# A change to a kernel

A Trainium2 kernel in Tile. Each change is traced through the code before it is run; then its result is given, and at the end why.

## The inputs

From the reference program:

~~~python
D_MODEL = 1024
BATCH = 1
SEQ = 1024
DEPTH = 1
SSM_D_INNER = D_MODEL
SSM_HEAD_DIM = 64
SSM_HEADS = SSM_D_INNER // SSM_HEAD_DIM
SSM_GROUPS = 4
SSM_STATE = 128
SSM_CONV = 4
SSM_CHUNK = 128
SSM_CONV_DIM = SSM_D_INNER + 2 * SSM_GROUPS * SSM_STATE
ATT_D = D_MODEL
ATT_HEAD_DIM = 64
ATT_HEADS = ATT_D // ATT_HEAD_DIM
ATT_BLOCK = 128
RMS_EPS = 1e-6
IN_SPLITS = (SSM_D_INNER, SSM_CONV_DIM, SSM_HEADS, ATT_D, ATT_D, ATT_D, ATT_HEADS, ATT_D, D_MODEL, D_MODEL)
IN_COLS = SSM_D_INNER + SSM_CONV_DIM + SSM_HEADS + 4 * ATT_D + ATT_HEADS + 2 * D_MODEL
kernel_name = 'hybrid_ssd_fox_gated_merge'
_drawn_inputs = setup_inputs
def setup_inputs(seed: int = 0) -> dict:
    key = jax.random.key(seed)
    ks = jax.random.split(key, 16)
    f32 = jnp.float32
    nl = DEPTH
    nrm = jax.random.normal
    x = nrm(ks[0], (BATCH, SEQ, D_MODEL), f32)
    pre_norm_g = 1.0 + 0.05 * nrm(ks[1], (nl, D_MODEL), f32)
    w_in = nrm(ks[2], (nl, D_MODEL, IN_COLS), f32) * D_MODEL ** -0.5
    conv_w = nrm(ks[3], (nl, SSM_CONV, SSM_CONV_DIM), f32) * SSM_CONV ** -0.5
    conv_b = 0.02 * nrm(ks[4], (nl, SSM_CONV_DIM), f32)
    dt0 = jnp.exp(jax.random.uniform(ks[5], (nl, SSM_HEADS), f32, minval=math.log(1e-3), maxval=math.log(1e-1)))
    dt_bias = dt0 + jnp.log(-jnp.expm1(-dt0))
    a_log = jnp.log(jax.random.uniform(ks[6], (nl, SSM_HEADS), f32, minval=1.0, maxval=16.0))
    d_skip = 1.0 + 0.1 * nrm(ks[7], (nl, SSM_HEADS), f32)
    ssm_norm_g = 1.0 + 0.05 * nrm(ks[8], (nl, SSM_D_INNER), f32)
    fgate_b = jax.random.uniform(ks[9], (nl, ATT_HEADS), f32, minval=1.0, maxval=4.0)
    w_branch_ssm = nrm(ks[10], (nl, SSM_D_INNER, D_MODEL), f32) * SSM_D_INNER ** -0.5
    w_branch_att = nrm(ks[11], (nl, ATT_D, D_MODEL), f32) * ATT_D ** -0.5
    w_out = nrm(ks[12], (nl, D_MODEL, D_MODEL), f32) * D_MODEL ** -0.5
    post_norm_g = 1.0 + 0.05 * nrm(ks[13], (nl, D_MODEL), f32)
    return {'x': x, 'pre_norm_g': pre_norm_g, 'w_in': w_in, 'conv_w': conv_w, 'conv_b': conv_b,
            'dt_bias': dt_bias, 'a_log': a_log, 'd_skip': d_skip, 'ssm_norm_g': ssm_norm_g,
            'fgate_b': fgate_b, 'w_branch_ssm': w_branch_ssm, 'w_branch_att': w_branch_att,
            'w_out': w_out, 'post_norm_g': post_norm_g}
def setup_inputs(seed=0):
    import zlib
    import numpy as np
    out = dict(_drawn_inputs(seed))
    spreads = {}
    factors = {'conv_b': 2.977}
    for name, (base, spread) in spreads.items():
        noise = np.random.default_rng([zlib.crc32(name.encode()), seed]).standard_normal(out[name].shape)
        drawn = base * np.exp(spread * noise) if base else spread * noise
        out[name] = __import__('jax').numpy.asarray(drawn.astype(out[name].dtype))
    for name, factor in factors.items():
        out[name] = (out[name] * factor).astype(out[name].dtype)
    return out
~~~

## The kernel

This version passes the check below. Parts that the changes do not touch are left out, as marked.

~~~python
import itertools
from contextlib import ExitStack
import concourse.bass as bass
from concourse import mybir
from concourse._compat import with_exitstack
from concourse.masks import make_identity
F32 = mybir.dt.float32
F32R = mybir.dt.float32r
BF16 = mybir.dt.bfloat16
AF = mybir.ActivationFunctionType
ALU = mybir.AluOpType
AX = mybir.AxisListType
PSUM = bass.MemoryType.PSUM
P = 128
T = 1024
D = 1024
NK = D // P
KH = NK // 2
NT = T // P
HALF = 512
NG = 4
HEADS = 16
EPS = 1e-6
NEG = -1.0e30
# ... lines 25 to 44 left out
def _interleave(main, main_cost, fill, fill_cost):
    done = [0.0, 0.0]
    gens = [main, fill]
    cost = [main_cost, max(fill_cost, 1e-9)]
    live = [True, True]
    while any(live):
        w = 0 if done[0] / cost[0] <= done[1] / cost[1] else 1
        if not live[w]:
            w = 1 - w
        try:
            done[w] += next(gens[w])
        except StopIteration:
            live[w] = False
            done[w] = 1e9
def _chain(*gens):
    for g in gens:
        yield from g
def _run(gen):
    for _ in gen:
        pass
def half(ch):
    return slice(ch * HALF, (ch + 1) * HALF)
@with_exitstack
def hybrid_layer(ctx: ExitStack, tc, a, out):
    nc = tc.nc
    const = ctx.enter_context(tc.tile_pool(name="const", bufs=1))
    gp = ctx.enter_context(tc.tile_pool(name="gp", bufs=4))
    ident = const.tile([P, P], F32, name="ident")
    make_identity(nc, ident)
    onesr = const.tile([P, P], F32R, name="onesr")
    ones = onesr.bitcast(F32)
    nc.vector.memset(ones, 1.0)
    tri = const.tile([P, P], F32, name="tri")
    nc.gpsimd.affine_select(tri, ones, [[1, P]], ALU.is_ge, 0.0, base=0, channel_multiplier=-1)
    stri = const.tile([P, P], F32, name="stri")
# ... lines 80 to 84 left out
    preg = cst[:, 80:88]
    ng = cst[:, 88:96]
    dsk = cst[:, 96:104]
    alog = cst[:, 104:120]
    bdf = cst[0:32, 120:121]
    epst = const.tile([P, 1], F32, name="epst")
    nc.vector.memset(epst, EPS)
    warm = const.tile([P, 1], F32, name="warm")
    nc.scalar.activation(warm, epst, AF.Sqrt)
# ... lines 94 to 100 stand in the diff
    gs_dram = tc.dram_tile([NK, P, T], F32, name="gs_dram")
    ga_dram = tc.dram_tile([NK, P, T], F32, name="ga_dram")
    qh_dram = tc.dram_tile([NK, P, T], F32, name="qh_dram")
    ql_dram = tc.dram_tile([NK, P, T], F32, name="ql_dram")
    kh_dram = tc.dram_tile([NK, P, T], F32, name="kh_dram")
    kl_dram = tc.dram_tile([NK, P, T], F32, name="kl_dram")
    v_dram = tc.dram_tile([NK, P, NT, P], F32, name="v_dram")
    ys_dram = tc.dram_tile([NK, P, T], F32, name="ys_dram")
    ya_dram = tc.dram_tile([NK, P, T], F32, name="ya_dram")
# ... lines 110 to 120 stand in the diff
    xp = phase_a.enter_context(tc.tile_pool(name="xp", bufs=1))
    XOPS = ("b11", "b21", "-b22", "t1", "-t2", "t3", "t4")
    xop = {
        n: tuple(xp.tile([P, KH, HALF], F32R, name=f"x{i}{part}") for part in "hl") for i, n in enumerate(XOPS)
    }
    def column_halves(key):
        if key[0] == "v":
            quad, j = divmod(key[1], 2)
            return [a["wv"][quad, h][:, :, j * P : (j + 1) * P] for h in range(2)]
        u = a["wu"][_UNIT[key]]
        return [u[:, 0:KH, :], u[:, KH:NK, :]]
    class Pair:
# ... lines 133 to 135 left out
        def load(self, names):
            for n in names:
                t = wp.tile([P, KH, P], F32, tag="raw", bufs=6, name="raw")
                nc.sync.dma_start(t, column_halves(self.keys[int(n[1]) - 1])[int(n[2]) - 1])
                self.raw[n] = t
# ... lines 141 to 146 left out
            t = wp.tile([P, KH, P], F32, tag="sum", bufs=2, name="sum")
# ... lines 148 to 181 left out
        def give(self, unit, ch, ps, s=None, how=None):
# ... lines 183 to 242 left out
        def through(self, pair):
            last = max(n for n, (p, _) in enumerate(self.steps) if p is pair)
            while self.at <= last:
                self.step()
                yield 2.75
    def tanh_gate(dram, i):
        t = {}
        def dst(ch):
            t[ch] = small()
            return t[ch]
        def post(ch):
            nc.scalar.activation(t[ch], t[ch], AF.Tanh, scale=0.5)
            nc.sync.dma_start(dram[i, :, half(ch)], t[ch])
        return dst, post
    def silu_gate(dram, i):
        t = {}
        def dst(ch):
            t[ch] = small()
            return t[ch]
        def post(ch):
            th = small()
            nc.scalar.activation(th, t[ch], AF.Tanh, scale=0.5)
            nc.vector.scalar_tensor_tensor(th, th, 1.0, t[ch], ALU.add, ALU.mult)
            nc.sync.dma_start(dram[i, :, half(ch)], th)
        return dst, post
    def parts(hdram, ldram, i, scale):
        t = {}
        def dst(ch):
            t[ch] = small()
            return t[ch]
        def post(ch):
            hi = small()
            nc.scalar.activation(hi.bitcast(F32R), t[ch], AF.Copy, scale=scale)
            nc.vector.scalar_tensor_tensor(t[ch].bitcast(F32R), t[ch], scale, hi, ALU.mult, ALU.subtract)
# ... lines 277 to 290 stand in the diff
        df = [prop.tile([32, HALF], F32, name=f"df{n}") for n in range(2)]
        def tiles_of(hf):
            tiles = []
            for j in range(4):
                t = hf * 4 + j
                xt = pro.tile([P, D], F32, tag="xt", bufs=4, name="xt")
                nc.sync.dma_start(xt, a["x"][t * P : (t + 1) * P, :])
                sqt = pro.tile([P, D], BF16, tag="sqt", bufs=1, name="sqt")
                nc.scalar.activation(sqt, xt, AF.Square, accum_out=ss[:, t : t + 1])
                nc.scalar.activation(rstd[:, t : t + 1], ss[:, t : t + 1], AF.Sqrt, bias=epst, scale=1.0 / D)
# ... lines 301 to 304 left out
        def turned(tiles, k):
            pt = prop.tile([P, HALF], F32, tag="pt", bufs=2, name="pt")
# ... lines 307 to 309 left out
        def put(name, j, src, sign=1.0):
# ... lines 311 to 316 left out
        tiles = tiles_of(0)
# ... lines 318 to 322 left out
        tiles = tiles_of(1)
        for j in range(KH):
            hi2 = []
            for k in (j, j + KH):
                pt = turned(tiles, k)
# ... lines 328 to 332 left out
            t1 = small()
            nc.vector.tensor_tensor(t1, b12, b11, ALU.subtract)
            put("t1", j, t1)
            t2 = small()
            nc.vector.tensor_tensor(t2, b22, t1, ALU.subtract)
            put("-t2", j, t2, -1.0)
            t3 = small()
            nc.vector.tensor_tensor(t3, b22, b12, ALU.subtract)
            put("t3", j, t3)
# ... lines 342 to 430 stand in the diff
                if "u" not in st:
                    st["u"] = sp.tile([P, T + 4], F32, tag="u", bufs=2, name="u")
                    nc.vector.memset(st["u"][:, 0:3], 0.0)
                return st["u"][:, 3 + ch * HALF : 3 + (ch + 1) * HALF]
            def chunk(ch):
                if name not in groups[g]:
                    tag = name[0:2] if name[0] == "x" else name
                    groups[g][name] = sp.tile([P, T], F32, tag=tag, bufs=2 if name[0] == "x" else 1, name=name)
                d = groups[g][name][:, half(ch)]
                u, o = st["u"], ch * HALF
                nc.scalar.activation(
                    d, u[:, o + 3 : o + 3 + HALF], AF.Identity, scale=cw[:, tile_idx, 3:4],
                    bias=cb[:, tile_idx : tile_idx + 1],
# ... lines 444 to 464 left out
                tr = pp.tile([P, HALF], F32, tag="tr", bufs=2, name="tr_v")
# ... lines 466 to 471 left out
        def ssd(g):
            xs, bt, ct = [groups[g][f"xs{j}"] for j in range(2)], groups[g]["bt"], groups[g]["ct"]
# ... lines 474 to 476 left out
            for c in range(NT):
                cs = slice(c * P, (c + 1) * P)
                csb = sp.tile([P, 4, P], F32, tag="csb", bufs=2, name="csb")
                nc.sync.dma_start(csb, cs_dram[hs, cs].unsqueeze(0).to_broadcast([P, 4, P]))
                tr = pp.tile([P, HALF], F32, tag="tr", bufs=2, name="tr")
                nc.tensor.transpose(tr[:, 0:P], xs[0][:, cs], ident)
                nc.tensor.transpose(tr[:, P : 2 * P], xs[1][:, cs], ident)
                xdt = sp.tile([P, 4, 64], F32, tag="xdt", bufs=2, name="xdt")
                nc.vector.tensor_tensor(
                    xdt, tr[:, 0 : 2 * P].rearrange("p (h d) -> p h d", h=4),
                    dtn[:, c, hs].unsqueeze(2).to_broadcast([P, 4, 64]), ALU.mult,
                )
                nc.tensor.matmul(tr[:, 3 * P :], bt[:, cs], ct[:, cs], start=True, stop=True)
                cbm = sp.tile([P, P], F32, tag="cbm", bufs=2, name="cbm")
# ... lines 491 to 501 stand in the diff
                    nc.scalar.activation(ce, csb, AF.Exp)
                    nc.gpsimd.tensor_tensor(ce, ce, ct[:, cs].unsqueeze(1).to_broadcast([P, 4, P]), ALU.mult)
                if c < NT - 1:
                    nc.tensor.transpose(tr[:, 2 * P : 3 * P], bt[:, cs], ident)
                    bn = sp.tile([P, P], F32, tag="bn", bufs=2, name="bn")
                    nc.scalar.activation(bn, tr[:, 2 * P : 3 * P], AF.Copy)
                    xe = sp.tile([P, 4, 64], F32, tag="xe", bufs=1, name="xe")
                    nc.gpsimd.tensor_tensor(
                        xe, xdt, tend[:, c, hs].unsqueeze(2).to_broadcast([P, 4, 64]), ALU.mult
                    )
                    st = pp.tile([P, 4, 64], F32, tag="st", bufs=1, name="st")
# ... lines 513 to 546 left out
        def gate_and_norm(g):
            xs = [groups[g][f"xs{j}"] for j in range(2)]
            for ch in range(2):
                sl = half(ch)
                sq = []
                for j in range(2):
                    z = small()
                    nc.sync.dma_start(z, zg_dram[2 * g + j, :, sl])
                    nc.vector.tensor_tensor(xs[j][:, sl], xs[j][:, sl], z, ALU.mult)
                    nc.scalar.activation(z, xs[j][:, sl], AF.Square)
                    sq.append(z)
                nc.vector.tensor_tensor(sq[0], sq[0], sq[1], ALU.add)
# ... lines 559 to 577 stand in the diff
        for g in range(NG):
            inputs.append((
                Pair((("b", g), ("c", g)), (conv(g, "bt", 8 + g), conv(g, "ct", 12 + g))),
                Pair(
                    (("x", 2 * g), ("x", 2 * g + 1)),
                    tuple(conv(g, f"xs{j}", 2 * g + j) for j in range(2)),
                ),
# ... lines 585 to 779 stand in the diff
            def evac(ch, sl, ps, i=i):
                msr = small("msr")
                nc.sync.dma_start(msr, ms_dram[i, :, sl])
                m = small("m")
                nc.sync.dma_start(m, ga_dram[i, :, sl])
                nc.vector.scalar_tensor_tensor(m, m, 1.0, ps, ALU.add, ALU.mult)
                nc.vector.tensor_tensor(m, m, msr, ALU.add)
# ... lines 787 to 794 stand in the diff
        wol = fp.tile([P, NK - 3, D], F32R, name="wol")
        for k in range(3, NK):
            raw = wq.tile([P, D], F32, tag="raw", name="raw")
            nc.sync.dma_start(raw, a["wo"][k * P : (k + 1) * P, :])
            nc.scalar.activation(woh[:, k - 3, :], raw, AF.Copy)
            nc.vector.tensor_tensor(wol[:, k - 3, :], raw, woh[:, k - 3, :], ALU.subtract)
            wo.append((woh[:, k - 3, :], wol[:, k - 3, :]))
        postg = fp.tile([P, D], F32, name="postg")
        nc.gpsimd.dma_start(postg, a["postg"])
        def out_mm(po, t, k, chs=(0, 1)):
            tsl = slice(t * P, (t + 1) * P)
            wh, wl = wo[k]
            for ch in chs:
                sl = half(ch)
# ... lines 809 to 816 left out
            sq = fp.tile([P, HALF], F32, tag="sq", bufs=2, name="sq")
# ... lines 818 to 885 left out
~~~

## The check

Each version is built for the chip and then run in the instruction-level simulator with its race detector on. The run must end, and the outputs must be finite and agree with the reference within bounds. A version can fail by a data race, a semaphore race, a deadlock, NaN or inf, wrong values, a read of memory that it has not written, or a refusal by the build. The simulator fills memory that was never written with NaN and refuses most reads of bytes that still belong to an earlier tile. Tile gives a tile its slot at its first write; tiles of one tag take their slots in the order in which the code first writes them, while other ready work may be reordered; a deadlock over slots is found when the kernel is built.

## Change 1, to the kernel above

~~~diff
--- before.py
+++ after.py
@@ -94,7 +94,10 @@
     eps4 = const.tile([P, 1], F32, name="eps4")
     nc.vector.memset(eps4, 4.0 * EPS)
     nc.vector.tensor_scalar(cst[:, 0:80], cst[:, 0:80], 0.5, None, ALU.mult)
-    f_dram = tc.dram_tile([HEADS, 2, T], F32, name="f_dram")
+    f_dram = tc.dram_tile([HEADS, T], F32, name="f_dram")
+    st_dram = tc.dram_tile([NK, 4, T], F32, name="st_dram")
+    r_dram = tc.dram_tile([NG, T], F32, name="r_dram")
+    rr_dram = tc.dram_tile([NG, T], F32, name="rr_dram")
     cs_dram = tc.dram_tile([HEADS, T], F32, name="cs_dram")
     zg_dram = tc.dram_tile([NK, P, T], F32, name="zg_dram")
     za_dram = tc.dram_tile([NK, P, T], F32, name="za_dram")
@@ -110,11 +113,7 @@
     ms_dram = tc.dram_tile([NK, P, T], F32, name="ms_dram")
     def small(name="th"):
         return gp.tile([P, HALF], F32, tag="th", name=name)
-    dtn = const.tile([P, NT, 32], F32, name="dtn")
-    da = const.tile([P, NT, HEADS], F32, name="da")
-    tend = const.tile([P, NT, HEADS], F32, name="tend")
-    cdec = const.tile([P, NT, HEADS], F32, name="cdec")
-    cscol = const.tile([P, NT, HEADS], F32, name="cscol")
+    nfcol = const.tile([P, NT, HEADS], F32, name="nfcol")
     phase_a = ExitStack()
     wp = phase_a.enter_context(tc.tile_pool(name="wp", bufs=1))
     pj = phase_a.enter_context(tc.tile_pool(name="pj", bufs=1, space=PSUM))
@@ -277,14 +276,11 @@
             nc.sync.dma_start(hdram[i, :, half(ch)], hi)
             nc.sync.dma_start(ldram[i, :, half(ch)], t[ch])
         return dst, post
-    df_scope = ExitStack()
-    dfp = df_scope.enter_context(tc.tile_pool(name="dfp", bufs=1, reuse_waits="tile"))
-    wdf = dfp.tile([P, NK, 32], F32, name="wdf")
-    nc.sync.dma_start(wdf, a["wdf"])
-    dft = dfp.tile([32, T], F32, name="dft")
-    with tc.tile_pool(name="pro", bufs=1, reuse_waits="tile") as pro, tc.tile_pool(
-        name="prop", bufs=1, space=PSUM, reuse_waits="tile"
+    with tc.tile_pool(name="pro", bufs=1, reuse_waits="tile", side="right") as pro, tc.tile_pool(
+        name="prop", bufs=1, space=PSUM, reuse_waits="tile", side="right"
     ) as prop:
+        wdf = pro.tile([P, NK, 32], F32, name="wdf")
+        nc.scalar.dma_start(wdf, a["wdf"])
         ss = pro.tile([P, NT], F32, name="ss")
         rstd = pro.tile([P, NT], F32, name="rstd")
         low = pro.tile([P, NK, HALF], F32, name="low")
@@ -342,89 +338,101 @@
             nc.vector.tensor_tensor(t2, t2, b21, ALU.subtract)
             put("t4", j, t2)
             put("-b22", j, b22, -1.0)
+        dft = [small("dft") for n in range(2)]
         for n in range(2):
-            nc.scalar.activation(dft[:, half(n)], df[n], AF.Identity, bias=bdf)
-    def dt_and_f(pool, pp):
-        fc = pool.tile([HEADS, T], F32, name="fc")
-        fr = pool.tile([HEADS, 2, T], F32, name="fr")
-        csr = pool.tile([HEADS, T], F32, name="csr")
-        u = pool.tile([P, NT, 32], F32, name="u")
-        zz = pool.tile([P, NT, 32], F32, name="zz")
-        z2 = pool.tile([P, NT, 32], F32, name="z2")
-        w_ea = pool.tile([P, 256 + HEADS], F32, name="w_ea")
-        w = w_ea[:, 0:256].rearrange("p (c h) -> p c h", c=NT)
-        ea = w_ea[:, 256:]
-        nc.vector.tensor_scalar(ea, alog, -1.0, None, ALU.mult)
-        pt = pp.tile([P, HALF], F32, tag="tr", bufs=2, name="pt_df")
-        for c in range(NT):
-            nc.tensor.transpose(pt[:, c * 32 : (c + 1) * 32], dft[:, c * P : (c + 1) * P], ident[0:32, 0:32])
-        nc.vector.tensor_copy(u, pt[:, 0 : NT * 32].rearrange("p (c h) -> p c h", c=NT))
-        nc.vector.scalar_tensor_tensor(w, u, -1.0, u, ALU.mult, ALU.max)
-        nc.scalar.activation(w_ea, w_ea, AF.Exp, scale=-1.0)
-        nc.vector.tensor_scalar(zz, w, 2.0, None, ALU.add)
-        nc.vector.reciprocal(zz, zz)
-        nc.vector.tensor_tensor(zz, zz, w, ALU.mult)
-        nc.vector.tensor_tensor(z2, zz, zz, ALU.mult)
-        nc.vector.tensor_scalar(w, z2, 1.0 / 17.0, 1.0 / 15.0, ALU.mult, ALU.add)
-        for n in (13, 11, 9, 7, 5, 3, 1):
-            nc.vector.tensor_tensor(w, w, z2, ALU.mult)
-            nc.vector.tensor_scalar(w, w, 1.0 / n, None, ALU.add)
-        nc.vector.tensor_tensor(w, w, zz, ALU.mult)
-        nc.vector.tensor_scalar(z2[:, :, 0:16], u[:, :, 0:16], 0.0, None, ALU.max)
-        nc.vector.tensor_scalar(z2[:, :, 16:32], u[:, :, 16:32], 0.0, None, ALU.min)
-        nc.vector.scalar_tensor_tensor(
-            dtn[:, :, 0:16], w[:, :, 0:16], 2.0, z2[:, :, 0:16], ALU.mult, ALU.add
-        )
-        nc.vector.scalar_tensor_tensor(
-            dtn[:, :, 16:32], w[:, :, 16:32], -2.0, z2[:, :, 16:32], ALU.mult, ALU.add
-        )
-        nc.vector.scalar_tensor_tensor(
-            da, dtn[:, :, 0:16], -1.0, ea.unsqueeze(1).to_broadcast([P, NT, HEADS]), ALU.mult, ALU.mult
-        )
-        daf = da.rearrange("p c h -> p (c h)")
-        pe_ = pp.tile([P, HALF], F32, tag="tr", bufs=2, name="pt_te")
-        nc.tensor.matmul(pe_[:, 0:P], stri, daf, start=True, stop=True)
-        nc.tensor.matmul(pe_[:, P : 2 * P], ones, daf, start=True, stop=True)
-        nc.tensor.matmul(pe_[:, 2 * P : 3 * P], tri, daf, start=True, stop=True)
-        nc.scalar.activation(tend, pe_[:, 0:P].rearrange("p (c h) -> p c h", c=NT), AF.Exp)
-        nc.scalar.activation(cdec, pe_[:, P : 2 * P].rearrange("p (c h) -> p c h", c=NT), AF.Exp)
-        nc.scalar.activation(cscol, pe_[:, 2 * P : 3 * P].rearrange("p (c h) -> p c h", c=NT), AF.Copy)
-        for ch in range(2):
-            pc = pp.tile([P, HALF], F32, tag="tr", bufs=2, name="pt_cs")
-            for j in range(4):
-                nc.tensor.matmul(pc[0:HEADS, j * P : (j + 1) * P], da[:, ch * 4 + j, :], tri, start=True, stop=True)
-            nc.scalar.activation(csr[:, half(ch)], pc[0:HEADS, :], AF.Copy)
-        nc.sync.dma_start(cs_dram, csr)
-        for ch in range(2):
-            pf = pp.tile([P, HALF], F32, tag="tr", bufs=2, name="pt_f")
-            for j in range(4):
-                c = ch * 4 + j
-                nc.tensor.matmul(
-                    pf[0:HEADS, j * P : (j + 1) * P], dtn[:, c, 16:32], tri, start=True, stop=True
+            nc.scalar.activation(dft[n][0:32, :], df[n], AF.Identity, bias=bdf)
+    with tc.tile_pool(name="ssm", bufs=1, reuse_waits="tile", side="right") as sp, tc.tile_pool(
+        name="ssmp", bufs=1, space=PSUM, reuse_waits="tile", side="right"
+    ) as pp:
+        dtn = sp.tile([P, NT, 32], F32, name="dtn")
+        da = sp.tile([P, NT, HEADS], F32, name="da")
+        tend = sp.tile([P, NT, HEADS], F32, name="tend")
+        cdec = sp.tile([P, NT, HEADS], F32, name="cdec")
+        cscol = sp.tile([P, NT, HEADS], F32, name="cscol")
+        groups = [{} for _ in range(NG)]
+        def dt_and_f(pool):
+            fc = pool.tile([P, T], F32, tag="xs", bufs=2, name="fc")[0:HEADS, :]
+            csr = pool.tile([P, T], F32, tag="xs", bufs=2, name="csr")[0:HEADS, :]
+            pair = [
+                pool.tile([P, 4, P], F32, tag="csb", bufs=2, name="t").rearrange("p a b -> p (a b)") for _ in range(2)
+            ]
+            u, zz, z2, w = (
+                pair[n][:, o : o + 256].rearrange("p (c h) -> p c h", c=NT) for n in range(2) for o in (0, 256)
+            )
+            ea = pool.tile([P, HEADS], F32, name="ea")
+            nc.scalar.activation(ea, alog, AF.Exp)
+            pt = pp.tile([P, HALF], F32, tag="tr", bufs=2, name="pt_df")
+            for c in range(NT):
+                nc.tensor.transpose(
+                    pt[:, c * 32 : (c + 1) * 32], dft[c // 4][0:32, (c % 4) * P : (c % 4 + 1) * P], ident[0:32, 0:32]
                 )
-            for j in range(4):
-                c = ch * 4 + j
-                if c == 0:
-                    nc.vector.tensor_copy(fc[:, 0:P], pf[0:HEADS, 0:P])
-                else:
-                    nc.vector.tensor_scalar(
-                        fc[:, c * P : (c + 1) * P], pf[0:HEADS, j * P : (j + 1) * P],
-                        fc[:, c * P - 1 : c * P], None, ALU.add,
+            nc.vector.tensor_copy(u, pt[:, 0 : NT * 32].rearrange("p (c h) -> p c h", c=NT))
+            yield 1.0
+            nc.vector.scalar_tensor_tensor(w, u, -1.0, u, ALU.mult, ALU.max)
+            nc.scalar.activation(w, w, AF.Exp, scale=-1.0)
+            nc.vector.tensor_scalar(zz, w, 2.0, None, ALU.add)
+            nc.vector.reciprocal(zz, zz)
+            nc.vector.tensor_tensor(zz, zz, w, ALU.mult)
+            nc.vector.tensor_tensor(z2, zz, zz, ALU.mult)
+            yield 3.0
+            nc.vector.tensor_scalar(w, z2, 1.0 / 17.0, 1.0 / 15.0, ALU.mult, ALU.add)
+            for n in (13, 11, 9, 7, 5, 3, 1):
+                nc.vector.tensor_tensor(w, w, z2, ALU.mult)
+                nc.vector.tensor_scalar(w, w, 1.0 / n, None, ALU.add)
+            nc.vector.tensor_tensor(w, w, zz, ALU.mult)
+            yield 3.0
+            nc.vector.tensor_scalar(z2[:, :, 0:16], u[:, :, 0:16], 0.0, None, ALU.max)
+            nc.vector.tensor_scalar(z2[:, :, 16:32], u[:, :, 16:32], 0.0, None, ALU.min)
+            nc.vector.scalar_tensor_tensor(
+                dtn[:, :, 0:16], w[:, :, 0:16], 2.0, z2[:, :, 0:16], ALU.mult, ALU.add
+            )
+            nc.vector.scalar_tensor_tensor(
+                dtn[:, :, 16:32], w[:, :, 16:32], -2.0, z2[:, :, 16:32], ALU.mult, ALU.add
+            )
+            nc.vector.scalar_tensor_tensor(
+                da, dtn[:, :, 0:16], -1.0, ea.unsqueeze(1).to_broadcast([P, NT, HEADS]), ALU.mult, ALU.mult
+            )
+            yield 3.0
+            daf = da.rearrange("p c h -> p (c h)")
+            pe_ = pp.tile([P, HALF], F32, tag="tr", bufs=2, name="pt_te")
+            nc.tensor.matmul(pe_[:, 0:P], stri, daf, start=True, stop=True)
+            nc.tensor.matmul(pe_[:, P : 2 * P], ones, daf, start=True, stop=True)
+            nc.tensor.matmul(pe_[:, 2 * P : 3 * P], tri, daf, start=True, stop=True)
+            nc.scalar.activation(tend, pe_[:, 0:P].rearrange("p (c h) -> p c h", c=NT), AF.Exp)
+            nc.scalar.activation(cdec, pe_[:, P : 2 * P].rearrange("p (c h) -> p c h", c=NT), AF.Exp)
+            nc.scalar.activation(cscol, pe_[:, 2 * P : 3 * P].rearrange("p (c h) -> p c h", c=NT), AF.Copy)
+            for ch in range(2):
+                pc = pp.tile([P, HALF], F32, tag="tr", bufs=2, name="pt_cs")
+                for j in range(4):
+                    nc.tensor.matmul(pc[0:HEADS, j * P : (j + 1) * P], da[:, ch * 4 + j, :], tri, start=True, stop=True)
+                nc.scalar.activation(csr[:, half(ch)], pc[0:HEADS, :], AF.Copy)
+                yield 3.0
+            nc.sync.dma_start(cs_dram, csr)
+            for ch in range(2):
+                pf = pp.tile([P, HALF], F32, tag="tr", bufs=2, name="pt_f")
+                for j in range(4):
+                    c = ch * 4 + j
+                    nc.tensor.matmul(
+                        pf[0:HEADS, j * P : (j + 1) * P], dtn[:, c, 16:32], tri, start=True, stop=True
                     )
-        nc.vector.tensor_scalar(fr[:, 0, :].bitcast(F32R), fc, -1.0, None, ALU.mult)
-        nc.vector.scalar_tensor_tensor(
-            fr[:, 1, :].bitcast(F32R), fc, -1.0, fr[:, 0, :], ALU.mult, ALU.subtract
-        )
-        nc.sync.dma_start(f_dram, fr)
-    with tc.tile_pool(name="dtp", bufs=1, reuse_waits="tile") as dtp, tc.tile_pool(
-        name="dtpp", bufs=1, space=PSUM, reuse_waits="tile"
-    ) as dtpp:
-        dt_and_f(dtp, dtpp)
-    df_scope.close()
-    with tc.tile_pool(name="ssm", bufs=1, reuse_waits="tile") as sp, tc.tile_pool(
-        name="ssmp", bufs=1, space=PSUM, reuse_waits="tile"
-    ) as pp:
-        groups = [{} for _ in range(NG)]
+                for j in range(4):
+                    c = ch * 4 + j
+                    if c == 0:
+                        nc.vector.tensor_scalar(fc[:, 0:P], pf[0:HEADS, 0:P], -1.0, None, ALU.mult)
+                    else:
+                        nc.vector.tensor_scalar(
+                            fc[:, c * P : (c + 1) * P], pf[0:HEADS, j * P : (j + 1) * P],
+                            -1.0, fc[:, c * P - 1 : c * P], ALU.mult, ALU.add,
+                        )
+                yield 3.0
+            nc.sync.dma_start(f_dram, fc)
+            pt = pp.tile([P, HALF], F32, tag="tr", bufs=2, name="pt_nf")
+            for c in range(NT):
+                nc.tensor.transpose(
+                    pt[:, c * HEADS : (c + 1) * HEADS], fc[:, c * P : (c + 1) * P], ident[0:HEADS, 0:HEADS]
+                )
+            nc.scalar.activation(nfcol, pt[:, 0 : NT * HEADS].rearrange("p (c h) -> p c h", c=NT), AF.Copy)
+            yield 1.0
         def conv(g, name, tile_idx):
             st = {"have": set()}
             def dst(ch):
@@ -491,11 +499,10 @@
                 nc.vector.tensor_tensor(cbm, tr[:, 3 * P :], tri, ALU.mult)
                 m4 = sp.tile([P, 4, P], F32, tag="m4", bufs=2, name="m4")
                 for h in range(4):
-                    nc.vector.tensor_scalar(
-                        m4[:, h, :], csb[:, h, :], cscol[:, c, 4 * g + h : 4 * g + h + 1], 0.0,
-                        ALU.subtract, ALU.min,
+                    nc.scalar.activation(
+                        m4[:, h, :], csb[:, h, :], AF.Relu, scale=-1.0, bias=cscol[:, c, 4 * g + h : 4 * g + h + 1]
                     )
-                nc.scalar.activation(m4, m4, AF.Exp)
+                nc.scalar.activation(m4, m4, AF.Exp, scale=-1.0)
                 nc.vector.tensor_tensor(m4, m4, cbm.unsqueeze(1).to_broadcast([P, 4, P]), ALU.mult)
                 if c > 0:
                     ce = sp.tile([P, 4, P], F32, tag="ce", bufs=1, name="ce")
@@ -559,19 +566,31 @@
                 sqp = wp.tile([P, 2, KH, P], F32R, tag="wop", bufs=4, name="sqp").rearrange("p a b c -> p a (b c)")
                 nc.scalar.activation(sqp[:, 0, :], sq[0], AF.Copy)
                 nc.vector.tensor_tensor(sqp[:, 1, :], sq[0], sqp[:, 0, :], ALU.subtract)
+                yield 2.0
                 pv = pp.tile([P, HALF], F32, tag="tr", bufs=2, name="pv")
                 for j in range(2):
                     nc.tensor.matmul(pv, onesr, sqp[:, j, :], start=(j == 0), stop=(j == 1))
-                r = sq[1]
-                nc.scalar.activation(r, pv, AF.Sqrt, bias=eps4, scale=1.0 / 256.0)
-                nc.vector.reciprocal(r, r)
+                row = sq[1][0:1, :]
+                nc.scalar.activation(row, pv[0:1, :], AF.Identity, bias=eps4[0:1, :], scale=1.0 / 256.0)
+                nc.sync.dma_start(r_dram[g : g + 1, sl], row)
+            rc = sp.tile([P, NT], F32, tag="rc", bufs=1, name="rc")
+            nc.sync.dma_start(rc, r_dram[g].rearrange("(b p) -> p b", p=P))
+            yield 2.0
+            nc.scalar.activation(rc, rc, AF.Sqrt)
+            nc.vector.reciprocal(rc, rc)
+            nc.sync.dma_start(rr_dram[g].rearrange("(b p) -> p b", p=P), rc)
+            yield 2.0
+            for ch in range(2):
+                sl = half(ch)
+                r = small()
+                nc.sync.dma_start(r, rr_dram[g : g + 1, sl].to_broadcast([P, HALF]))
                 for j in range(2):
                     i = 2 * g + j
-                    y = sq[0] if j else small()
                     nc.vector.scalar_tensor_tensor(
-                        y, xs[j][:, sl], ng[:, i : i + 1], r, ALU.mult, ALU.mult
+                        xs[j][:, sl], xs[j][:, sl], ng[:, i : i + 1], r, ALU.mult, ALU.mult
                     )
-                    nc.sync.dma_start(ys_dram[i, :, sl], y)
+                    nc.sync.dma_start(ys_dram[i, :, sl], xs[j][:, sl])
+                yield 1.0
         def both(kind, i, handler):
             return Pair(((kind, 2 * i), (kind, 2 * i + 1)), (handler(2 * i), handler(2 * i + 1)))
         inputs, fills = [], []
@@ -585,195 +604,176 @@
             ))
             fills.append([
                 both("z", g, lambda i: silu_gate(zg_dram, i)),
-                both("gs", g, lambda i: tanh_gate(gs_dram, i)),
-                both("v", g, values),
                 both("q", g, lambda i: parts(qh_dram, ql_dram, i, 0.125)),
                 both("k", g, lambda i: parts(kh_dram, kl_dram, i, 1.0)),
-                both("ga", g, lambda i: tanh_gate(ga_dram, i)),
-                both("za", g, lambda i: silu_gate(za_dram, i)),
+                both("v", g, values),
             ])
-        stream = Stream([p for g in range(NG) for p in (*inputs[g], *fills[g])])
+        late = [both("za", g, lambda i: silu_gate(za_dram, i)) for g in range(4)]
+        late += [both("gs", g, lambda i: tanh_gate(gs_dram, i)) for g in range(4)]
+        late += [both("ga", g, lambda i: tanh_gate(ga_dram, i)) for g in range(4)]
+        stream = Stream([p for g in range(NG) for p in (*inputs[g], *fills[g])] + late)
+        norm = dt_and_f(sp)
+        next(norm)
+        _run(stream.through(inputs[0][0]))
         for g in range(NG):
-            _run(stream.through(inputs[g][1]))
-            _run(stream.through(fills[g][0]))
-            rest = 7 * (len(fills[g]) - (2 if g == NG - 1 else 1))
-            _interleave(ssd(g), 24.0, stream.through(fills[g][-2 if g == NG - 1 else -1]), 2.75 * rest)
-            gate_and_norm(g)
-        _run(stream.through(fills[-1][-1]))
-    phase_a.close()
-    wq = ctx.enter_context(tc.tile_pool(name="wq", bufs=2))
-    pmm = ctx.enter_context(tc.tile_pool(name="pmm", bufs=2, space=PSUM))
-    def load_split(src, shape):
-        raw = wq.tile(shape, F32, tag="raw", name="raw")
-        nc.sync.dma_start(raw, src)
-        wh = wq.tile(shape, F32R, tag="wh", bufs=3, name="wh")
-        nc.scalar.activation(wh, raw, AF.Copy)
-        wl = wq.tile(shape, F32R, tag="wl", bufs=3, name="wl")
-        nc.vector.tensor_tensor(wl, raw, wh, ALU.subtract)
-        return wh, wl
-    def product(src, xh, xl, evac):
-        wh, wl = load_split(src, [P, NK, P])
-        for ch in range(2):
-            sl = half(ch)
-            ps = pmm.tile([P, HALF], F32, tag="mm", name="ps_in")
-            for k in range(NK):
-                nc.tensor.matmul(ps, wh[:, k, :], xh[k][:, sl], start=(k == 0), stop=False)
-                nc.tensor.matmul(ps, wh[:, k, :], xl[k][:, sl], start=False, stop=False)
-                nc.tensor.matmul(ps, wl[:, k, :], xh[k][:, sl], start=False, stop=(k == NK - 1))
-            evac(ch, sl, ps)
-            yield 5.2
-    def split_rows(pool, dram, name):
-        yh = [pool.tile([P, T], F32R, name=f"{name}h{i}") for i in range(NK)]
-        yl = [pool.tile([P, T], F32R, name=f"{name}l{i}") for i in range(NK)]
-        for i in range(NK):
-            raw = wq.tile([P, T], F32, tag="raw", name="raw_y")
-            nc.sync.dma_start(raw, dram[i])
-            nc.scalar.activation(yh[i], raw, AF.Copy)
-            nc.vector.tensor_tensor(yl[i], raw, yh[i], ALU.subtract)
-        return yh, yl
-    brs = ExitStack()
-    bs = brs.enter_context(tc.tile_pool(name="brs", bufs=1, reuse_waits="tile", side="right"))
-    ysh, ysl = split_rows(bs, ys_dram, "ys")
-    def ssm_product(i):
-        def evac(ch, sl, ps):
-            g = small()
-            nc.sync.dma_start(g, gs_dram[i, :, sl])
-            nc.vector.scalar_tensor_tensor(g, g, 1.0, ps, ALU.add, ALU.mult)
-            nc.sync.dma_start(ms_dram[i, :, sl], g)
-        return product(a["wbs"][i], ysh, ysl, evac)
-    with tc.tile_pool(name="att", bufs=1, reuse_waits="tile") as ap, tc.tile_pool(
-        name="attp", bufs=1, space=PSUM, reuse_waits="tile"
+            _interleave(norm, 10.0, stream.through(fills[g][0]), 2 * 19.25)
+            _interleave(ssd(g), 24.0, stream.through(fills[g][3]), 3 * 19.25)
+            norm = gate_and_norm(g)
+        _interleave(norm, 10.0, stream.through(late[0]), 19.25)
+    with tc.tile_pool(name="att", bufs=1, reuse_waits="tile", side="right") as ap, tc.tile_pool(
+        name="attp", bufs=1, space=PSUM, reuse_waits="tile", side="right"
     ) as pp:
-        sets = []
-        for ch, n in ((0, 0), (0, 1), (1, 0)):
-            s = {
-                name: [ap.tile([P, HALF], F32R, name=f"{name}{e}_{ch}{n}") for e in range(2)]
-                for name in ("qa", "ka", "qb", "kb")
-            }
-            nc.vector.memset(s["qb"][1][0:64, :].bitcast(F32), 0.0)
-            nc.gpsimd.memset(s["kb"][1][0:64, :].bitcast(F32), 0.0)
-            nc.vector.memset(s["qb"][0][64:66, :].bitcast(F32), 1.0)
-            nc.vector.memset(s["qb"][1][0:2, :].bitcast(F32), 1.0)
-            sets.append(s)
-        identb = ap.tile([P, P], BF16, name="identb")
-        nc.vector.tensor_copy(identb, ident)
-        maskb = ap.tile([P, P], BF16, name="maskb")
-        mtmp = small("mtmp")
-        nc.vector.tensor_scalar(mtmp[:, 0:P], stri, 0.0, None, ALU.mult)
-        nc.gpsimd.affine_select(
-            mtmp[:, 0:P], mtmp[:, 0:P], [[-1, P]], ALU.is_ge, NEG, base=0, channel_multiplier=1
-        )
-        nc.vector.tensor_copy(maskb, mtmp[:, 0:P])
-        def operands(hp, ch):
-            return sets[hp % 2] if ch == 0 else sets[2]
-        def load(hp, ch):
-            s = operands(hp, ch)
-            sl = half(ch)
+        nmr = ap.tile([P, T], F32R, name="nmr")
+        nc.vector.memset(nmr.bitcast(F32), 0.0)
+        def att_heads(hp):
+            qk = {}
+            for n, dram in (("qh", qh_dram), ("kh", kh_dram), ("ql", ql_dram), ("kl", kl_dram)):
+                qk[n] = ap.tile([P, T], F32R, tag=n, name=n)
+                nc.sync.dma_start(qk[n].bitcast(F32), dram[hp])
+            fb = []
             for e in range(2):
-                r = slice(64 * e, 64 * e + 64)
-                o = slice(64 * (1 - e), 64 * (1 - e) + 64)
-                r0 = 64 * (1 - e)
-                nc.sync.dma_start(s["ka"][e][r, :].bitcast(F32), kh_dram[hp, r, sl])
-                nc.sync.dma_start(s["ka"][e][o, :].bitcast(F32), kh_dram[hp, r, sl])
-                nc.sync.dma_start(s["kb"][e][r, :].bitcast(F32), kl_dram[hp, r, sl])
-                nc.sync.dma_start(s["kb"][e][r0 : r0 + 2, :].bitcast(F32), f_dram[2 * hp + e, :, sl])
-                nc.sync.dma_start(s["qa"][e][r, :].bitcast(F32), qh_dram[hp, r, sl])
-                nc.sync.dma_start(s["qa"][e][o, :].bitcast(F32), ql_dram[hp, r, sl])
-                nc.sync.dma_start(s["qb"][e][r, :].bitcast(F32), qh_dram[hp, r, sl])
-        vs = {}
-        def load_v(hp):
-            vs[hp] = ap.tile([P, NT, P], F32, tag="v", bufs=2, name="v")
-            nc.sync.dma_start(vs[hp], v_dram[hp])
-        def att_heads(hp):
-            v = vs.pop(hp)
-            av = None
+                fb.append(ap.tile([P, T], F32, tag="w", bufs=2, name="fb"))
+                nc.sync.dma_start(fb[e], f_dram[2 * hp + e : 2 * hp + e + 1, :].to_broadcast([P, T]))
+            stat = ap.tile([P, 2, 2, NT], F32R, tag="stat", bufs=2, name="stat")
+            statf = stat.bitcast(F32)
+            rows = [slice(64 * e, 64 * e + 64) for e in range(2)]
             for i in range(NT - 1, -1, -1):
-                isl = slice(i % 4 * P, (i % 4 + 1) * P)
-                q = operands(hp, i // 4)
+                isl = slice(i * P, (i + 1) * P)
                 n = (i + 1) * P
-                spans = [(0, n)] if n <= HALF else [(0, HALF), (HALF, n)]
-                pts = []
+                mx = ap.tile([P, 2], F32, tag="mx", bufs=4, name="mx")
+                sf = [ap.tile([P, T], F32, tag="p", bufs=4, name="sf") for e in range(2)]
                 for e in range(2):
-                    kk = slice(0, 66) if e == 0 else slice(0, 128)
-                    nm = ap.tile([P, 3], F32, tag="nm", bufs=4, name="nm")
-                    sm = ap.tile([P, 2], F32, tag="sm", bufs=4, name="sm")
-                    ss_ = []
-                    for j, (c0, c1) in enumerate(spans):
-                        s = pp.tile([P, HALF], F32, tag="s", bufs=3, name="s")
-                        ss_.append(s)
-                        w = c1 - c0
-                        last = c1 == n
-                        k = operands(hp, j)
-                        nc.tensor.matmul(s[:, 0:w], q["qa"][e][:, isl], k["ka"][e][:, 0:w], start=True, stop=False)
+                    nc.gpsimd.affine_select(
+                        fb[e][:, isl], fb[e][:, isl], [[-1, P]], ALU.is_ge, NEG, base=0, channel_multiplier=1
+                    )
+                for c0 in range(0, n, HALF):
+                    c1 = min(c0 + HALF, n)
+                    w = c1 - c0
+                    s = [pp.tile([P, HALF], F32, tag="s", bufs=3, name="s") for e in range(2)]
+                    for m, (x, y) in enumerate((("qh", "kh"), ("qh", "kl"), ("ql", "kh"))):
+                        for e in range(2):
+                            nc.tensor.matmul(
+                                s[e][:, 0:w], qk[x][rows[e], isl], qk[y][rows[e], c0:c1],
+                                start=(m == 0), stop=(m == 2),
+                            )
+                    for e in range(2):
+                        nc.vector.tensor_tensor_reduce(
+                            sf[e][:, c0:c1], s[e][:, 0:w], fb[e][:, c0:c1], 1.0,
+                            -3.0e38 if c0 == 0 else mx[:, e : e + 1], ALU.add, ALU.max, mx[:, e : e + 1],
+                        )
+                nc.vector.tensor_scalar(stat[:, 0, :, i], mx, -1.0, None, ALU.mult)
+                sm = ap.tile([P, 2], F32, tag="sm", bufs=4, name="sm")
+                for e in range(2):
+                    nc.scalar.activation(
+                        sf[e][:, 0:n], sf[e][:, 0:n], AF.Exp, bias=statf[:, 0, e, i : i + 1],
+                        accum_out=sm[:, e : e + 1],
+                    )
+                nc.vector.tensor_scalar(sm, sm, 2.0, None, ALU.mult)
+                nc.vector.reciprocal(statf[:, 1, :, i], sm)
+                yield 0.3 + 0.18 * (i + 1)
+            tp = pp.tile([P, HALF], F32, tag="s", bufs=3, name="tp")
+            nc.tensor.transpose(tp[0:32, 0:P], statf.rearrange("p a e i -> p (a e i)"), ident)
+            st = ap.tile([32, P], F32, tag="st", bufs=2, name="st")
+            nc.scalar.activation(st, tp[0:32, 0:P], AF.Copy)
+            nc.sync.dma_start(st_dram[hp].rearrange("a (i p) -> (a i) p", p=P), st)
+            for e in range(2):
+                nc.sync.dma_start(nmr[64 * e : 64 * e + 1, :].bitcast(F32), st_dram[hp, e : e + 1, :])
+            v = ap.tile([P, NT, P], F32, tag="w", bufs=2, name="v")
+            nc.sync.dma_start(v, v_dram[hp])
+            rb = ap.tile([P, T], F32, tag="w", bufs=2, name="rb")
+            for e in range(2):
+                nc.sync.dma_start(rb[rows[e], :], st_dram[hp, 2 + e : 3 + e, :].to_broadcast([64, T]))
+            yield 7.0
+            for h in range(2):
+                av = pp.tile([P, HALF], F32, tag="av", bufs=1, name="av")
+                last = 4 * h + 3
+                for b in range(last + 1):
+                    bsl = slice(b * P, (b + 1) * P)
+                    q0 = max(b * P, h * HALF)
+                    q1 = (h + 1) * HALF
+                    w = q1 - q0
+                    s = [pp.tile([P, HALF], F32, tag="s", bufs=3, name="sT") for e in range(2)]
+                    for m, (x, y) in enumerate((("kh", "qh"), ("kl", "qh"), ("kh", "ql"))):
+                        for e in range(2):
+                            nc.tensor.matmul(
+                                s[e][:, 0:w], qk[x][rows[e], bsl], qk[y][rows[e], q0:q1], start=(m == 0), stop=False
+                            )
+                    for e in range(2):
+                        nc.tensor.matmul(s[e][:, 0:w], onesr[rows[e], :], nmr[rows[e], q0:q1], start=False, stop=True)
+                    pt = ap.tile([P, T], F32, tag="p", bufs=4, name="pt").rearrange("p (e q) -> p e q", e=2)
+                    for e in range(2):
+                        nc.scalar.activation(
+                            pt[:, e, 0:w], s[e][:, 0:w], AF.Exp, bias=nfcol[:, b, 2 * hp + e : 2 * hp + e + 1]
+                        )
+                    if b >= 4 * h:
+                        nc.gpsimd.affine_select(
+                            pt[:, :, 0:P], pt[:, :, 0:P], [[0, 2], [1, P]], ALU.is_ge, 0.0, base=0,
+                            channel_multiplier=-1,
+                        )
+                    for e in range(2):
                         nc.tensor.matmul(
-                            s[:, 0:w], q["qb"][e][kk, isl], k["kb"][e][kk, 0:w], start=False, stop=not last
+                            av[rows[e], q0 - h * HALF : HALF], v[:, b, rows[e]], pt[:, e, 0:w],
+                            start=(b == 0), stop=(b == last), skip_group_check=True,
                         )
-                        if last:
-                            nc.tensor.matmul(s[:, w - P : w], identb, maskb, start=False, stop=True)
-                        nc.vector.tensor_reduce(nm[:, j : j + 1], s[:, 0:w], AX.X, ALU.max, negate=True)
-                    if len(spans) == 2:
-                        nc.vector.tensor_tensor(nm[:, 2:3], nm[:, 0:1], nm[:, 1:2], ALU.min)
-                    bias = nm[:, 2:3] if len(spans) == 2 else nm[:, 0:1]
-                    p = ap.tile([P, NT, P], F32, tag="p", bufs=3, name="p")
-                    pf = p.rearrange("p b q -> p (b q)")[:, 0:n]
-                    for j, (c0, c1) in enumerate(spans):
-                        nc.scalar.activation(
-                            pf[:, c0:c1], ss_[j][:, 0 : c1 - c0], AF.Exp, bias=bias, accum_out=sm[:, j : j + 1]
-                        )
-                    if len(spans) == 2:
-                        nc.vector.tensor_tensor(sm[:, 0:1], sm[:, 0:1], sm[:, 1:2], ALU.add)
-                    sm = sm[:, 0:1]
-                    nc.vector.reciprocal(sm, sm)
-                    nc.gpsimd.tensor_scalar(pf, pf, sm, 0.5, ALU.mult, ALU.mult)
-                    hp_pts = []
-                    for b0 in range(0, i + 1, 4):
-                        nb = min(4, i + 1 - b0)
-                        tp = pp.tile([P, 4, P], F32, tag="t", bufs=2, name="tp")
-                        for b in range(nb):
-                            nc.tensor.transpose(tp[:, b, :], p[:, b0 + b, :], ident)
-                        pt = ap.tile([P, 4, P], F32, tag="pt", bufs=6, name="pt")
-                        if (e + b0 // 4) % 2 == 0:
-                            nc.vector.tensor_copy(pt[:, 0:nb, :], tp[:, 0:nb, :])
-                        else:
-                            nc.scalar.activation(pt[:, 0:nb, :], tp[:, 0:nb, :], AF.Copy)
-                        hp_pts.append(pt)
-                    pts.append(hp_pts)
-                if i % 4 == 3:
-                    av = pp.tile([P, HALF], F32, tag="av", bufs=1, name="av")
-                asl = slice((i % 4) * P, (i % 4 + 1) * P)
-                for b in range(i + 1):
-                    for e in range(2):
-                        h0 = e * 64
-                        nc.tensor.matmul(
-                            av[e * 64 : e * 64 + 64, asl], v[:, b, h0 : h0 + 64], pts[e][b // 4][:, b % 4, :],
-                            start=(b == 0), stop=(b == i),
-                        )
-                if i % 4 == 0:
-                    sl = half(i // 4)
-                    z = small()
-                    nc.sync.dma_start(z, za_dram[hp, :, sl])
-                    nc.vector.tensor_tensor(z, av, z, ALU.mult)
-                    nc.sync.dma_start(ya_dram[hp, :, sl], z)
-                yield 0.6 * (i + 1)
-        load_v(0)
-        load(0, 1)
-        load(0, 0)
-        for hp in range(NK):
-            if hp < NK - 1:
-                load_v(hp + 1)
-                load(hp + 1, 0)
-            heads = att_heads(hp)
-            fill = ssm_product(hp) if hp < 6 else iter(())
-            _interleave(itertools.islice(heads, 4), 15.6, itertools.islice(fill, 1), 5.2)
-            if hp < NK - 1:
-                load(hp + 1, 1)
-            _interleave(heads, 6.0, fill, 5.2)
-    _run(ssm_product(6))
-    with tc.tile_pool(name="brb", bufs=1, reuse_waits="tile") as bp:
-        yh, yl = split_rows(bp, ya_dram, "ya")
-        _run(ssm_product(7))
+                    yield 0.2 + 1.8 * w / HALF
+                sl = half(h)
+                z = small()
+                nc.sync.dma_start(z, za_dram[hp, :, sl])
+                nc.gpsimd.tensor_tensor(z, z, rb[:, sl], ALU.mult)
+                nc.vector.tensor_tensor(z, av, z, ALU.mult)
+                nc.sync.dma_start(ya_dram[hp, :, sl], z)
+        _interleave(_chain(*(att_heads(hp) for hp in range(NK - 1))), 7 * 38.0, stream.through(late[-1]), 11 * 19.25)
+        phase_a.close()
+        wq = ctx.enter_context(tc.tile_pool(name="wq", bufs=2))
+        pmm = ctx.enter_context(tc.tile_pool(name="pmm", bufs=2, space=PSUM))
+        def load_split(src, shape):
+            raw = wq.tile(shape, F32, tag="raw", name="raw")
+            nc.sync.dma_start(raw, src)
+            wh = wq.tile(shape, F32R, tag="wh", bufs=3, name="wh")
+            nc.scalar.activation(wh, raw, AF.Copy)
+            wl = wq.tile(shape, F32R, tag="wl", bufs=3, name="wl")
+            nc.vector.tensor_tensor(wl, raw, wh, ALU.subtract)
+            return wh, wl
+        def product(src, xh, xl, evac):
+            wh, wl = load_split(src, [P, NK, P])
+            for ch in range(2):
+                sl = half(ch)
+                ps = pmm.tile([P, HALF], F32, tag="mm", name="ps_in")
+                for k in range(NK):
+                    nc.tensor.matmul(ps, wh[:, k, :], xh[k][:, sl], start=(k == 0), stop=False)
+                    nc.tensor.matmul(ps, wh[:, k, :], xl[k][:, sl], start=False, stop=False)
+                    nc.tensor.matmul(ps, wl[:, k, :], xh[k][:, sl], start=False, stop=(k == NK - 1))
+                evac(ch, sl, ps)
+                yield 5.2
+        def split_rows(pool, dram, name):
+            yh = [pool.tile([P, T], F32R, name=f"{name}h{i}") for i in range(NK)]
+            yl = [pool.tile([P, T], F32R, name=f"{name}l{i}") for i in range(NK)]
+            def go():
+                for i in range(NK):
+                    raw = wq.tile([P, T], F32, tag="raw", name="raw_y")
+                    nc.sync.dma_start(raw, dram[i])
+                    nc.scalar.activation(yh[i], raw, AF.Copy)
+                    nc.vector.tensor_tensor(yl[i], raw, yh[i], ALU.subtract)
+                    yield 1.2
+            return yh, yl, go()
+        brs = ExitStack()
+        bs = brs.enter_context(tc.tile_pool(name="brs", bufs=1, reuse_waits="tile"))
+        ysh, ysl, go = split_rows(bs, ys_dram, "ys")
+        def ssm_product(i):
+            def evac(ch, sl, ps):
+                g = small()
+                nc.sync.dma_start(g, gs_dram[i, :, sl])
+                nc.vector.scalar_tensor_tensor(g, g, 1.0, ps, ALU.add, ALU.mult)
+                nc.sync.dma_start(ms_dram[i, :, sl], g)
+            return product(a["wbs"][i], ysh, ysl, evac)
+        _interleave(att_heads(NK - 1), 30.0, _chain(go, ssm_product(0)), 30.0)
+    for i in range(1, 6):
+        _run(ssm_product(i))
+    with tc.tile_pool(name="brb", bufs=1, reuse_waits="tile", side="right") as bp:
+        yh, yl, go = split_rows(bp, ya_dram, "ya")
+        _interleave(_chain(*(ssm_product(i) for i in (6, 7))), 21.0, go, 10.0)
         brs.close()
-        big = ctx.enter_context(tc.tile_pool(name="big", bufs=1, reuse_waits="tile", side="right"))
+        big = ctx.enter_context(tc.tile_pool(name="big", bufs=1, reuse_waits="tile"))
         mh = big.tile([P, NK, T], F32R, name="mh")
         ml = big.tile([P, NK, T], F32R, name="ml")
         for i in range(NK):
@@ -787,8 +787,8 @@
                 nc.scalar.activation(mh[:, i, sl], m, AF.Copy)
                 nc.vector.tensor_tensor(ml[:, i, sl], m, mh[:, i, sl], ALU.subtract)
             _run(product(a["wba"][i], yh, yl, evac))
-    with tc.tile_pool(name="fin", bufs=1, reuse_waits="tile") as fp, tc.tile_pool(
-        name="finp", bufs=6, space=PSUM, reuse_waits="tile"
+    with tc.tile_pool(name="fin", bufs=1, reuse_waits="tile", side="right") as fp, tc.tile_pool(
+        name="finp", bufs=6, space=PSUM, reuse_waits="tile", side="right"
     ) as pp:
         wo = [load_split(a["wo"][k * P : (k + 1) * P, :], [P, D]) for k in range(3)]
         woh = fp.tile([P, NK - 3, D], F32R, name="woh")
~~~

### Trace

1. The diff, hunk by hunk.
 - DRAM: `f_dram` becomes [16, 1024]; `st_dram`, `r_dram` and `rr_dram` are new.
 - Constants: `dtn`, `da`, `tend`, `cdec`, `cscol` move to pool `ssm`; `nfcol` is added.
 - Prologue: the `dfp` pool goes, `wdf` moves to `pro` and loads from the scalar queue; the pools go to side "right".
 - `dft` becomes two `small` tiles (tag "th", bufs=4). `dt_and_f` becomes a generator whose scratch shares tags "xs" (bufs=2) and "csb" (bufs=2).
 - `ssd`: the decay mask is formed by Relu and Exp on ScalarE.
 - `gate_and_norm` becomes a generator; the root goes through `r_dram`, tile `rc` and `rr_dram`.
 - Schedule: `fills` shrink, `late` is added, norm is interleaved with the stream.
 - Attention is rewritten with tags "s", "av", "w", "p", "stat", `nmr`; later pools change sides.

2. `ssd` mask. Before: exp(min(csb - cscol, 0)). Now Relu gives max(cscol - csb, 0), and Exp with scale -1 gives exp(-max(cscol - csb, 0)), which is the same number. The bias is a [P,1] SBUF operand, which the Trainium skill lists as legal. Closed.

3. `dft` and `ea`. `ea` is now exp(alog); formerly alog was negated and then taken through Exp with scale -1, again exp(alog). For `dft`, only partitions 0 to 31 are written and only `dft[c // 4][0:32, ...]` is read. Column (c % 4) * 128 ends at 512. Both reads fall before the first `yield 1.0`, which `next(norm)` reaches. The two "th" slots can then be released. Closed.

4. Tag "csb". `pair` gives two [128, 512] tiles: tile 0 holds u and zz, tile 1 holds z2 and w, 256 columns each. u is first written before the first yield, w in the next segment. `ssd` makes its own csb tiles only after norm has been run out. Tag order is pair, pair, then ssd, and the last accesses of the pair are in the dtn segment. No cycle there.

5. Tag "xs". Who writes first? `fc` and `csr` ask for `tag="xs", bufs=2`. In `conv`, `tag = name[0:2] if name[0] == "x"` makes "xs0" and "xs1" both tag "xs", also with bufs=2. So four tiles compete for two slots: csr, fc, xs0 of group 0 and xs1 of group 0. The slot is given at first write, so the early `pool.tile` calls for `fc` and `csr` reserve nothing. The order has to be counted through `_interleave`.

6. Segments of `dt_and_f` after `next(norm)`:
 - call 1: w, zz, z2, ends at 3.0;
 - call 2: the polynomial, 3.0;
 - call 3: dtn, da, 3.0;
 - call 4: pe_, tend, cdec, cscol, then `pt_cs` for ch = 0 and the first write of csr, 3.0;
 - call 5: csr ch = 1;
 - call 6: DMA of csr to `cs_dram`, then the first write of `fc`.

7. The stream side for g = 0. `_run(stream.through(inputs[0][0]))` has already done bt and ct. `stream.through(fills[0][0])` runs every step up to the z pair, so it covers `inputs[0][1]` (xs0 and xs1) and then z. The removed line `rest = 7 * (...)` with `2.75 * rest` gives seven steps a pair, and 2 * 19.25 = 38.5 = 14 * 2.75 agrees: the xs pair is complete at step 7, the z pair at step 14.

8. `_interleave(norm, 10.0, ..., 38.5)` by hand. Each of main calls 1 to 7 adds 0.3, each fill step 0.0714.
 - 0 <= 0: call 1, main 0.3.
 - Fill steps 1 to 5: 0.357.
 - Call 2, main 0.6. Fill steps 6 to 9: 0.643.
 - Call 3, main 0.9. Fill steps 10 to 13: 0.929.
 - Call 4, main 1.2: csr is first written here.
 - Fill step 14 and the end of fill; then calls 5 to 8.
 So thirteen fill steps precede the first write of csr, six more than the xs pair needs. The yields of norm in this stretch sum to 22 against a stated cost of 10, which is why the fill runs ahead.

9. Are xs0 and xs1 written in those steps? Their seven products are done at step 7. `chunk` creates the tile and writes it at once by `nc.scalar.activation(d, ...)`. Exactly when the Stream hands over results is in lines left out; the handover would have to be held back more than six steps, into the z pair's last products, to change the order. On the printed counts the tag order is xs0, xs1, csr, fc.

10. Can csr then get a slot? It needs xs0 or xs1 of group 0 to be released, which happens after all their accessors. Those include, in `ssd(0)`, `nc.tensor.transpose(tr[:, 0:P], xs[0][:, cs], ident)` for all eight chunks, and in `gate_and_norm(0)` the multiplies and the `ys_dram` stores. `ssd(0)` loads `csb` from `cs_dram`, which is written only by `nc.sync.dma_start(cs_dram, csr)`. `gate_and_norm(0)` is created after `ssd(0)` and is the last user of xs; the printed tr chain also needs `csb` for m4.

11. Does reordering break the circle? The xs0 release needs the chunk loop of `ssd(0)`. Its scratch rotates through two slots (csb, tr, m4), so chunks after the first few cannot run until the earlier ones have consumed their csb, which waits on `cs_dram`, which waits on csr, which waits on the xs0 release. Other ready work may move, but tiles of one tag keep code order, so csr cannot overtake xs0. The circle closes. It is a cycle over slots, found while scheduling the build.

12. Later groups. `gate_and_norm(g)` is interleaved with the stream that writes xs of g+1. There the new xs waits on the old ones, whose readers (z, sqp, r, rc) take no data from the new xs in the printed lines. No such cycle through csr and `cs_dram` is visible there.

13. Norm values. `row` on partition 0 holds mean + 4 eps; `rc` transposes through DRAM, takes Sqrt and reciprocal, and the result comes back broadcast by DMA. Each DRAM tile has one writer per group row before its read. Closes.

14. Attention. `stat[:, 0, :, i]` is written as F32R and the same rounded -max serves as Exp bias and, through `st_dram`, as `nmr`, so both sides agree. `nmr` is zeroed, with only rows 0 and 64 filled, so the ones matmul adds one value per query. `fb` masking on the diagonal runs with i falling from 7, so later i never read a masked block. `sm` doubled then inverted keeps the former factor 0.5. For `av`, b = 0 starts over the full 512 columns in each half and the e halves write different quadrants. PSUM tags s 3 + av 1 are four banks. No fault found.

15. Weighing. The arithmetic changes hold. The fault found, and one met already at build, is tag "xs": csr and fc come third and fourth behind xs0 and xs1, whose release depends on csr. The forecast is a deadlock over slots. The remaining doubt is the Stream's unseen handover timing.

Verdict before the run: it deadlocks (chance of passing: 13 in 100).

### Result

The version deadlocked.

~~~text
DeadlockException: Deadlock detected!
Tile u_2043 (needed by I-2044, InstMemset from kernel.py::441) is waiting for a slot of tag 'u' (without tag= or offset=, a tile's tag is its name) of pool 'ssm' (bufs=2); all of that tag's slots are held by u_1852, u_1934.
Tile csr_441 (needed by I-979, InstActivation from kernel.py::408) is waiting for a slot of tag 'xs' of pool 'ssm' (bufs=2); all of that tag's slots are held by xs0_672, xs1_792.
Tile pt_f_1008 (needed by I-1009, InstMatmult from kernel.py::415) is waiting for a slot of tag 'tr' of pool 'ssmp' (bufs=2); all of that tag's slots are held by pt_cs_1001, pt_cs_974.
Tile raw_1918 (needed by I-1919, InstDMACopy from kernel.py::138) is waiting for a slot of tag 'raw' (without tag= or offset=, a tile's tag is its name) of pool 'wp' (bufs=6); all of that tag's slots are held by raw_1587, raw_1687, raw_1689, raw_1835, raw_1837, raw_1916.
Tile bt_1855 (needed by I-1856, InstActivation from kernel.py::449) is waiting for a slot of tag 'bt' (without tag= or offset=, a tile's tag is its name) of pool 'ssm' (bufs=1); all of that tag's slots are held by bt_499.
Tile pc_1883 (needed by I-1884, InstMatmult from kernel.py::173) is waiting for a slot of tag 'c' of pool 'pj' (bufs=1); all of that tag's slots are held by pc_1671.
Tile sum_1955 (needed by I-1956, InstTensorTensor from kernel.py::147) is waiting for a slot of tag 'sum' (without tag= or offset=, a tile's tag is its name) of pool 'wp' (bufs=2); all of that tag's slots are held by sum_1765, sum_1830.
If the tiles on a line above must be live at the same time, raise bufs= for their tag or give some of them another tag.
  line 882, in kernel: with tile.TileContext(nc, schedule_with_timeline_sim=True) as tc:
~~~

## Trying a fix

Steps 5 to 11 found this fault. The message ties to them: `csr_441` waits for tag 'xs' of pool 'ssm', bufs=2, held by `xs0_672` and `xs1_792`. The `u`, `bt`, `tr`, `raw`, `pc` and `sum` lines fit as followers. The norm must be issued before the new xs tiles; step 12's overlap shares that order, so one loop edit serves both.

~~~diff
--- before.py
+++ after.py
@@ -615,7 +615,7 @@
         norm = dt_and_f(sp)
         next(norm)
-        _run(stream.through(inputs[0][0]))
         for g in range(NG):
-            _interleave(norm, 10.0, stream.through(fills[g][0]), 2 * 19.25)
+            _interleave(norm, 10.0, stream.through(inputs[g][0]), 19.25)
+            _run(stream.through(fills[g][0]))
             _interleave(ssd(g), 24.0, stream.through(fills[g][3]), 3 * 19.25)
             norm = gate_and_norm(g)
~~~

`_interleave` drains `norm` beside the b and c pair only, so tag "xs" is first written as csr, fc, xs0, xs1; csr and fc are released without any xs. In later groups `gate_and_norm` also takes its "th" tiles before the new xs. No tile is added, so space totals stay. The risk left is an unprinted handover in the Stream, or a fault in the rewritten attention or pool sides that the deadlock hid. Chance of passing: 68 in 100.

The patched version passed the check.

The run confirms that the listed cycle is gone and that no second fault shows in the check; the patched version was not run on a chip. The patch cures the fault: csr and fc take the "xs" slots first and free them without any xs tile. It gives up the interleaving of `norm` with the x and z pairs in the loop and leaves the one with the b and c pair, which for group 0 is new, since change 1 ran that pair alone. The try says that the norm must come before the new xs tiles, but only `dt_and_f` in group 0 holds csr and fc, so the printed message shows the need for that group alone. The reordering in later groups was not tested alone, so a fault there is not shown.

## Why change 1 failed

The deciding rule comes from the stated check: a tile gets its slot at its first write, and tiles of one tag are first written in code order. The early `pool.tile` calls therefore reserve nothing.

Before the change, `fc` and `csr` lived in pool `dtp`, and `dt_and_f(dtp, dtpp)` ran to its end before pool `ssm` was opened. They shared no slots with the xs tiles, and `cs_dram` was filled by code that came before any xs tile.

On a chip. The build stops while the instructions are being ordered, so no program exists and nothing reaches a chip.

The trace in hindsight. Steps 5 to 11 decided it. Step 10 is loose in saying that "the printed tr chain also needs `csb` for m4": the tr tile feeds xdt, cbm and bn without reading `csb`, and the need enters at m4, which is formed from `csb` and `cscol` and then multiplied by cbm. The circle stands, since m4 cannot be formed, nor the slots of cbm be released, before `cs_dram` is filled. Step 8's counts hold on recount: thirteen fill steps before call 4, and yields of 22 in calls 1 to 8. Step 9 rested on the left-out Stream handover; the message settles it, xs0 and xs1 came first. Step 4's view that tag csb makes no cycle fits the message and the patched version, which keeps the pair on that tag. Step 12 calls `z`, `sqp`, `r` and `rc` readers of xs; they are tiles of the chain in `gate_and_norm`, and the readers are its instructions. Steps 13 and 14 gain support from the patched version, which keeps that code. Step 13's "one writer per group row" is not exact: the loop over `ch` stores each row of `r_dram` in two halves, both before `rc` loads it.

To carry over. When scratch borrows a tag from tiles written by an interleaved generator, count the yields to find which is first written; if the earlier tiles hold every slot of the tag and none of them can be released before the later tile's data is produced, the slots deadlock.
